# A change to a kernel

A Trainium2 kernel in raw Bass. Each change is traced through the code before it is run; then its result is given, and at the end why.

## The inputs

From the reference program:

~~~python
D_MODEL = 1024
BATCH = 1
SEQ = 2048
DEPTH = 1
MIX_WIDTH = D_MODEL
RET_WIDTH = MIX_WIDTH // 2
CONV_WIDTH = MIX_WIDTH - RET_WIDTH
RET_HEADS = 4
RET_HEAD_DIM = RET_WIDTH // RET_HEADS
CHUNK = 128
CONV_KERNEL = 31
MEM_LEN = 256
XATTN_HEADS = 4
XATTN_HEAD_DIM = D_MODEL // XATTN_HEADS
D_FF = 4 * D_MODEL
ROPE_THETA = 10000.0
EPS = 1e-6
IN_COLS = 4 * RET_WIDTH + 2 * CONV_WIDTH
kernel_name = "hybrid_retention_conformer_xattn_block"
_drawn_inputs = setup_inputs
def setup_inputs(seed: int = 0) -> dict:
    key = jax.random.key(seed)
    ks = jax.random.split(key, 24)
    f32 = jnp.float32
    def nrm(k, shape, scale):
        return jax.random.normal(k, shape, f32) * scale
    def gain(k, shape):
        return 1.0 + 0.05 * jax.random.normal(k, shape, f32)
    g0 = 1.0 - 2.0 ** (-5.0 - np.arange(RET_HEADS, dtype=np.float32))
    base_logit = jnp.asarray(np.log(g0) - np.log1p(-g0), f32)
    return {
        "x": jax.random.normal(ks[0], (BATCH, SEQ, D_MODEL), f32),
        "mem": jax.random.normal(ks[1], (BATCH, MEM_LEN, D_MODEL), f32),
        "positions": jnp.broadcast_to(jnp.arange(SEQ, dtype=jnp.int32), (BATCH, SEQ)),
        "mix_norm_w": gain(ks[2], (DEPTH, D_MODEL)),
        "w_in": nrm(ks[3], (DEPTH, D_MODEL, IN_COLS), D_MODEL ** -0.5),
        "ret_decay_f": base_logit[None] + 0.1 * jax.random.normal(ks[4], (DEPTH, RET_HEADS), f32),
        "ret_decay_b": base_logit[None] + 0.1 * jax.random.normal(ks[5], (DEPTH, RET_HEADS), f32),
        "ret_gn_w": gain(ks[6], (DEPTH, RET_WIDTH)),
        "ret_gn_b": nrm(ks[7], (DEPTH, RET_WIDTH), 0.02),
        "conv_w": nrm(ks[8], (DEPTH, CONV_KERNEL, 1, CONV_WIDTH), CONV_KERNEL ** -0.5),
        "conv_b": nrm(ks[9], (DEPTH, CONV_WIDTH), 0.02),
        "conv_ln_w": gain(ks[10], (DEPTH, CONV_WIDTH)),
        "conv_ln_b": nrm(ks[11], (DEPTH, CONV_WIDTH), 0.02),
        "w_out": nrm(ks[12], (DEPTH, MIX_WIDTH, D_MODEL), MIX_WIDTH ** -0.5),
        "xattn_norm_w": gain(ks[13], (DEPTH, D_MODEL)),
        "mem_norm_w": gain(ks[14], (DEPTH, D_MODEL)),
        "w_xq": nrm(ks[15], (DEPTH, D_MODEL, D_MODEL), D_MODEL ** -0.5),
        "w_xkv": nrm(ks[16], (DEPTH, D_MODEL, 2 * D_MODEL), D_MODEL ** -0.5),
        "w_xo": nrm(ks[17], (DEPTH, D_MODEL, D_MODEL), D_MODEL ** -0.5),
        "mlp_norm_w": gain(ks[18], (DEPTH, D_MODEL)),
        "w_ff1": nrm(ks[19], (DEPTH, D_MODEL, D_FF), D_MODEL ** -0.5),
        "w_ff2": nrm(ks[20], (DEPTH, D_FF, D_MODEL), D_FF ** -0.5),
        "final_norm_w": gain(ks[21], (D_MODEL,)),
    }
def setup_inputs(seed=0):
    import zlib
    import numpy as np
    out = dict(_drawn_inputs(seed))
    spreads = {}
    factors = {'ret_gn_w': 2.829,
     'ret_gn_b': 7.245,
     'conv_b': 3.812,
     'conv_ln_b': 6.903,
     'xattn_norm_w': 8.0,
     'mem_norm_w': 8.0,
     'mlp_norm_w': 6.601}
    for name, (base, spread) in spreads.items():
        noise = np.random.default_rng([zlib.crc32(name.encode()), seed]).standard_normal(out[name].shape)
        drawn = base * np.exp(spread * noise) if base else spread * noise
        out[name] = __import__('jax').numpy.asarray(drawn.astype(out[name].dtype))
    for name, factor in factors.items():
        out[name] = (out[name] * factor).astype(out[name].dtype)
    return out
~~~

## The kernel

This version passes the check below. Parts that the changes do not touch are left out, as marked.

~~~python
from contextlib import ExitStack
import numpy as np
import concourse.bass as bass
from concourse import mybir
F32 = mybir.dt.float32
F32R = mybir.dt.float32r
I32 = mybir.dt.int32
ALU = mybir.AluOpType
ACT = mybir.ActivationFunctionType
AX = mybir.AxisListType
P = 128
ROPE_THETA = 10000.0
# ... lines 13 to 15 left out
def build(nc, x, mem, positions, mix_norm_w, w_in, ret_decay_f, ret_decay_b, ret_gn_w, ret_gn_b,
          conv_w, conv_b, conv_ln_w, conv_ln_b, w_out, xattn_norm_w, mem_norm_w,
          w_xq, w_xkv, w_xo, mlp_norm_w, w_ff1, w_ff2, final_norm_w, rope_freq, out):
    S, D = x.shape[1], x.shape[2]
    M = mem.shape[1]
    KT = D // P
    NC = 512
    NS = S // NC
    HALF = S // 2
    NH = HALF // NC
    R = ret_gn_w.shape[1]
    CW = conv_b.shape[1]
    CT = CW // P
    TAPS = conv_w.shape[1]
    PAD = TAPS // 2
    HEADS = ret_decay_f.shape[1]
# ... lines 32 to 35 left out
    FF = w_ff1.shape[2]
    FG = FF // D
# ... lines 38 to 41 left out
    G_PROJ = G_MEM + KT
    PROJ = [("a", 16, 4), ("V", 0, 1), ("b", 20, 4), ("V", 1, 1), ("q", 0, 4), ("K", 0, 1),
            ("k", 4, 4), ("K", 1, 1), ("v", 8, 4), ("g", 12, 4)]
    GP = sum(b[2] for b in PROJ)
    BP = len(PROJ)
    CUM = [sum(b[2] for b in PROJ[:i]) for i in range(BP + 1)]
    G_HALF0 = G_PROJ + HEADS * GP
    G_XQ = NH * KT
    G_XO = G_XQ + XH * 8
    G_FF = G_XO + NH * KT
    G_PER_HALF = G_FF + FG * 2 * NH * KT
    J_HALF0 = HEADS * BP
    J_XQ, J_XO, J_FF = KT, 2 * KT, 3 * KT
    J_PER_HALF = J_FF + FG * 2 * KT
    N_PER_HALF = KT + FG * KT
    H_XQ, H_XO, H_FF = 16, 32, 48
    H_PER_HALF = H_FF + FG * 16
    Q_PER_HALF = 48
    xT_d = nc.dram_tensor("xT_d", [KT, P, NS, NC], F32).ap()
    proj_d = nc.dram_tensor("proj_d", [16, P, S], F32).ap()
    conv_d = nc.dram_tensor("conv_d", [CT, P, S], F32).ap()
    y_d = nc.dram_tensor("y_d", [KT, P, S], F32).ap()
# ... lines 64 to 67 left out
    with es:
        def sem(name):
            return es.enter_context(nc.semaphore(name))
        def alloc(stack, name, shape, dt):
            return stack.enter_context(nc.sbuf_tensor(name, shape, dt))
        wraw = alloc(es, "wraw", [P, 2, KT, P], F32)
        whi = alloc(es, "whi", [P, 2, KT, P], F32R)
        wlo = alloc(es, "wlo", [P, 2, KT, P], F32R)
        ident = alloc(es, "ident", [P, P], F32)
        mean_mat = alloc(es, "mean_mat", [P, P], F32)
        vec = alloc(es, "vec", [P, 60], F32)
# ... lines 79 to 89 left out
        V_MIX, V_MEM, V_XN, V_MLP, V_FIN, V_CB, V_LNW, V_LNB, V_GNW, V_GNB = 0, 8, 16, 24, 32, 40, 44, 48, 52, 56
        ps = es.enter_context(nc.psum_tensor("ps", [P, 8, NC], F32))
# ... lines 92 to 113 left out
        with ExitStack() as s2:
# ... lines 115 to 130 left out
            sg = b2("sg", (P, NS, NC))
            w1 = b2("w1", (P, 2, NC))
            cv = b2("cv", (P, CT, NC))
# ... lines 134 to 145 stand in the diff
            ssq = b3("ssq", (P, NH, NC))
# ... lines 147 to 152 stand in the diff
        vec_in, vec_mm, vec_ok = sem("vec_in"), sem("vec_mm"), sem("vec_ok")
        w_full = [sem("w_full0"), sem("w_full1")]
        w_scaled = sem("w_scaled")
        w_hi = sem("w_hi")
        w_ready = sem("w_ready")
        mm_done = sem("mm_done")
# ... lines 159 to 171 left out
        def released(eng, g):
            eng.wait_ge(bank_free, g + 1 + G0)
        def wait_alone(eng, which, value):
            eng.wait_ge(which, value)
            eng.sem_inc(passed, 1)
        def leave_phase(eng):
            eng.drain().then_inc(phase, 1)
        def end_phase(eng, n):
            leave_phase(eng)
            eng.wait_ge(phase, 5 * n)
# ... lines 182 to 187 left out
        r_q, r_k, q_rot, k_rot = sem("r_q"), sem("r_k"), sem("q_rotd"), sem("k_rotd")
        kt_mm, vt_mm, kt_ev, vt_ev = sem("kt_mm"), sem("vt_mm"), sem("kt_ev"), sem("vt_ev")
# ... lines 190 to 194 left out
        sgd, gate, y_st = sem("sgd"), sem("gate"), sem("y_st")
        c_in, c_me, c_cen, c_sq, c_va, c_std, c_rc, c_mul, c_aff, c_sig, c_out, c_st = (
            sem(n) for n in ("c_in", "c_me", "c_cen", "c_sq", "c_va", "c_std", "c_rc", "c_mul", "c_aff", "c_sig", "c_out", "c_st"))
        y_in = [sem(f"y_in{k}") for k in range(KT)]
        r_in = [sem(f"r_in{k}") for k in range(KT)]
        ysp_hi, ysp_lo = sem("ysp_hi"), sem("ysp_lo")
        hi_done, lo_done, z_up = sem("hi_done"), sem("lo_done"), sem("z_up")
        sq_done, ss_zero, ss_done = sem("sq_done"), sem("ss_zero"), sem("ss_done")
# ... lines 203 to 206 left out
        zf, f_tr, f_cp = sem("zf"), sem("f_tr"), sem("f_cp")
        f_st = [sem("f_st0"), sem("f_st1")]
        @block.sync
        def _(sp):
            def load_weights(j, slot, src):
                sp.wait_ge(w_ready, j + 1)
                sp.dma_start(wraw[:, slot, :, :], src.rearrange("(k p) m -> p k m", p=P)).then_inc(w_full[slot], 16)
# ... lines 214 to 259 left out
            sp.wait_ge(mm_done, G_PROJ + GP * (HEADS - 1) + CUM[8])
# ... lines 261 to 268 left out
            sp.wait_ge(mm_done, G_HALF0)
# ... lines 270 to 273 left out
                sp.wait_ge(st_st[n], 16 * 4 * HEADS)
            sp.wait_ge(acc_st, 16 * HEADS)
# ... lines 276 to 281 stand in the diff
            load_v(1)
            sp.wait_ge(q_rot, 1)
            load_q(1)
            for h in range(HEADS):
                if h + 1 < HEADS:
                    sp.wait_ge(gate, 4 * (h + 1))
                    load_g(h + 1)
                if h + 2 < HEADS:
                    sp.wait_ge(k_rot, h + 2)
                    load_k(h + 2)
                    sp.wait_ge(vt_mm, 4 * (h + 2))
# ... lines 293 to 298 stand in the diff
                sp.dma_start(conv_chunk(y_d[HEADS:HEADS + CT], h), cv[:, :, :]).then_inc(c_st, 16)
# ... lines 300 to 311 stand in the diff
                    for s in range(2):
                        load_weights(J + J_XQ + 2 * i + s, s, w_xq[0, :, bass.ds((2 * i + s) * P, P)])
                with sp.Fori(0, KT // 2) as i:
                    for s in range(2):
                        load_weights(J + J_XO + 2 * i + s, s, w_xo[0, :, bass.ds((2 * i + s) * P, P)])
                with sp.Fori(0, FG) as g:
                    with sp.Fori(0, KT // 2) as i:
                        for s in range(2):
                            load_weights(J + J_FF + 16 * g + 2 * i + s, s,
                                         w_ff1[0, :, bass.ds((KT * g + 2 * i + s) * P, P)])
                    with sp.Fori(0, KT // 2) as i:
                        for s in range(2):
                            load_weights(J + J_FF + 16 * g + KT + 2 * i + s, s,
                                         w_ff2[0, bass.ds(g * D, D), bass.ds((2 * i + s) * P, P)])
        @block.gpsimd
        def _(pool):
            pool.memset(ident[:, :], 0.0).then_inc(consts, 1)
# ... lines 329 to 340 left out
            def split_weights(j, full, slot, used, norm=None, count=None):
                pool.wait_ge(w_full[slot], full)
                if norm is not None:
                    pool.tensor_tensor(wraw[:, slot, :, :], wraw[:, slot, :, :],
                                       vec[:, norm:norm + KT].unsqueeze(2).to_broadcast([P, KT, P]),
                                       ALU.mult).then_inc(w_scaled, 1)
                    pool.wait_ge(w_scaled, count + 1)
                if used is not None:
                    wait_alone(pool, mm_done, used)
                pool.tensor_scalar(whi[:, slot, :, :], wraw[:, slot, :, :], 1.0, 0.0, ALU.mult, ALU.add).then_inc(w_hi, 1)
                pool.wait_ge(w_hi, j + 1)
                pool.tensor_tensor(wlo[:, slot, :, :], wraw[:, slot, :, :], whi[:, slot, :, :],
                                   ALU.subtract).then_inc(w_ready, 1)
# ... lines 354 to 387 left out
            def silu(h):
                for i in range(4):
                    pool.wait_ge(sgd, 4 * h + i + 1)
                    pool.tensor_tensor(sg[:, i, :], gb[:, i * NC:(i + 1) * NC], sg[:, i, :], ALU.mult).then_inc(gate, 1)
            def gated(h):
                for i in range(4):
                    pool.wait_ge(gate, 4 * h + i + 1)
# ... lines 395 to 401 left out
            pool.wait_ge(mm_done, G_HALF0)
            pool.wait_ge(bank_free, G_HALF0 + G0)
# ... lines 404 to 413 left out
            pool.wait_ge(l_qs, 32)
            pool.tensor_tensor(qsb[:, :], qsb[:, :], sin_t[:, :], ALU.mult).then_inc(p_qs, 1)
# ... lines 416 to 434 stand in the diff
                    for r in range(2):
                        used = G + (2 * (KT - 2 + r) + 2 if hh == 0 else G_XQ + 8 * (hh - 1) + 2 * r + 2)
                        split_weights(J + J_XQ + 2 * hh + r, L + 16 * (4 + hh), r, used, V_XN, N + 2 * hh + r)
                for s in range(2):
                    split_weights(J + J_XO + s, L + 16 * 8, s, G + G_XQ + 24 + 2 * s + 2)
                with pool.Fori(1, KT // 2) as i:
                    for s in range(2):
                        split_weights(J + J_XO + 2 * i + s, L + 16 * 8 + 16 * i, s, G + G_XO + 4 * i + 2 * s - 2)
                with pool.Fori(0, FG) as g:
                    with pool.Fori(0, KT // 2) as i:
                        for s in range(2):
                            split_weights(J + J_FF + 16 * g + 2 * i + s, L + 16 * 12 + 128 * g + 16 * i, s,
                                          G + G_FF + 32 * g + 4 * i + 2 * s - 2, V_MLP, N + KT + KT * g + 2 * i + s)
                    with pool.Fori(0, KT // 2) as i:
                        for s in range(2):
                            split_weights(J + J_FF + 16 * g + KT + 2 * i + s, L + 16 * 12 + 128 * g + 64 + 16 * i, s,
# ... lines 451 to 464 stand in the diff
            pe.wait_ge(consts, 10)
            pe.wait_ge(vec_in, 16 * 11)
            pe.transpose(ps[:, 4, 0:60], vrow[0:60, :], ident[0:60, 0:60]).then_inc(vec_mm, 1)
            pe.transpose(ps[:, 5, 0:TAPS * CT], trow[0:TAPS * CT, :],
                         ident[0:TAPS * CT, 0:TAPS * CT]).then_inc(vec_mm, 1)
            with pe.Fori(0, NS) as n:
                for k in range(KT):
# ... lines 472 to 474 left out
                    for t in range(4):
                        last = pe.transpose(ps[:, k % 4, t * P:(t + 1) * P],
                                            xt[:, k // 4, t, (k % 4) * P:(k % 4 + 1) * P], ident[:, :])
                    last.then_inc(mm_done, 1)
# ... lines 479 to 483 left out
            for k in range(KT):
                bank_ready(G_MEM + k)
                for t in range(2):
                    last = pe.transpose(ps[:, k % 4, t * P:(t + 1) * P], memt[:, t, k * P:(k + 1) * P], ident[:, :])
                last.then_inc(mm_done, 1)
# ... lines 489 to 492 left out
            with pe.Fori(0, HEADS) as c:
                for b, (kind, col, groups) in enumerate(PROJ):
# ... lines 495 to 502 left out
                    if b >= 2 and PROJ[b - 1][0] == "V":
# ... lines 504 to 506 left out
                        for t in range(2):
                            last = pe.transpose(ps[:, 6 + r, t * P:(t + 1) * P], kz[:, r, t * P:(t + 1) * P], ident[:, :])
                        last.then_inc(vt_mm0, 1)
            leave_phase(pe)
            def key_tokens(h):
                pe.wait_ge(k_rot, h + 1)
                for i in range(4):
                    for c in range(4):
                        cc = 4 * i + c
                        last = pe.transpose(ps[:, 4 + i, c * P:(c + 1) * P], k_rot_b[:, cc * P:(cc + 1) * P], ident[:, :])
                    last.then_inc(kt_mm, 1)
            def value_tokens(h):
                pe.wait_ge(l_v, 16 * h + 16)
                for i in range(4):
                    pe.wait_ge(kt_ev, 4 * h + i + 1)
                    for c in range(4):
                        cc = 4 * i + c
                        last = pe.transpose(ps[:, 4 + i, c * P:(c + 1) * P], vb[:, cc * P:(cc + 1) * P], ident[:, :])
                    last.then_inc(vt_mm, 1)
            def core(h):
# ... lines 527 to 530 left out
                for i in range(4):
                    for c in range(4):
                        cc = 4 * i + c
                        last = pe.matmul(ps[:, i, c * P:(c + 1) * P], k_tok[:, cc, :], v_f[:, cc, :], start=True, stop=True)
# ... lines 535 to 538 left out
                for i in reversed(range(4)):
                    for c in range(4):
                        cc = 4 * i + c
                        last = pe.matmul(ps[:, 4 + i, c * P:(c + 1) * P], k_tok[:, cc, :], v_b[:, cc, :], start=True, stop=True)
# ... lines 543 to 545 left out
                for i in range(4):
                    for c in range(4):
                        cc = 4 * i + c
                        last = pe.matmul(ps[:, i, c * P:(c + 1) * P], k_rot_b[:, cc * P:(cc + 1) * P],
# ... lines 550 to 553 left out
                for i in range(4):
                    pe.wait_ge(s_ev, 4 * h + i + 1)
                    for c in range(4):
# ... lines 557 to 560 left out
                        last = pe.matmul(o, st_b[:, cc, :], q_b[:, cc * P:(cc + 1) * P], start=False, stop=True)
# ... lines 562 to 565 left out
            def norms(h):
                pe.wait_ge(c_in, 16 * h + 16)
                pe.wait_ge(cen, 4 * h + 4)
                for c in range(CT):
                    last = pe.matmul(ps[:, 1, :], mean_mat[:, :], cv[:, c, :], start=(c == 0), stop=(c == CT - 1))
                last.then_inc(c_me, 1)
# ... lines 572 to 593 left out
            end_phase(pe, 2)
            def stats(h, count, first):
                pe.wait_ge(ss_done, 2 + count)
                if first is not None:
# ... lines 598 to 618 stand in the diff
                        for n in range(NH):
                            bank_ready(G + G_XQ + 8 * hh + 2 * r + n)
                            gemm(2 * r + n, r, lambda k: bhi[:, k, n, :], lambda k: blo[:, k, n, :], NC,
# ... lines 622 to 624 left out
                    def scores(t):
# ... lines 626 to 629 left out
                        for r in range(2):
                            a, b = (q[:, 6 + r, n, tt * P:(tt + 1) * P] for q in (ahi, alo))
                            pe.matmul(o, a, kh[:, r, 0, :], start=(r == 0), stop=False)
                            pe.matmul(o, a, kh[:, r, 1, :], start=False, stop=False)
                            last = pe.matmul(o, b, kh[:, r, 0, :], start=False, stop=(r == 1))
                        last.then_inc(sc_mm, 1)
                    pe.wait_ge(n_sq, 6 * h + 2)
                    scores(0)
                    for t in range(8):
# ... lines 639 to 642 left out
                        for m in range(2):
                            last = pe.transpose(ps[:, 6 + t % 2, m * P:(m + 1) * P], pr[:, t % 2, m * P:(m + 1) * P], ident[:, :])
                        last.then_inc(pt_mm, 1)
                        if t % 4 == 3:
                            n = t // 4
                            pe.wait_ge(pt_lo, T + t + 3)
                            for d in range(2):
                                bank_ready(G + G_XQ + 8 * hh + 4 + 2 * n + d)
                                o = ps[:, 2 * n + d, :]
                                for m in range(2):
                                    pe.matmul(o, vh[:, d, 0, m, :], pth[:, m, :], start=(m == 0), stop=False)
                                    pe.matmul(o, vh[:, d, 0, m, :], ptl[:, m, :], start=False, stop=False)
                                    last = pe.matmul(o, vh[:, d, 1, m, :], pth[:, m, :], start=False, stop=(m == 1))
                                last.then_inc(mm_done, 1)
                with pe.Fori(0, KT // 2) as i:
                    product(i, G + G_XO, J + J_XO, ahi, alo, lambda k: released(pe, G + G_XQ + 8 * (k // 2) + 6 + k % 2))
                stats(h, Q_PER_HALF * h + 32, lambda: pe.wait_ge(p_exp, 32 * h + 32 + 2))
                with pe.Fori(0, FG) as g:
                    with pe.Fori(0, KT // 2) as i:
                        product(i, G + G_FF + 32 * g, J + J_FF + 16 * g, bhi, blo,
                                lambda k: pe.wait_ge(lo_done, H + H_XO + 2 * k + 2))
                    with pe.Fori(0, KT // 2) as i:
# ... lines 665 to 680 stand in the diff
            for v in (mix_norm_w, mem_norm_w, xattn_norm_w, mlp_norm_w, final_norm_w.rearrange("(a n) -> a n", a=1),
                      conv_b, conv_ln_w, conv_ln_b, ret_gn_w, ret_gn_b):
                n = v.shape[1] // P
                act.dma_start(vrow[at:at + n, :], v.rearrange("a (k p) -> (a k) p", p=P)).then_inc(vec_in, 16)
                at += n
            act.dma_start(trow[0:TAPS * CT, :], conv_w.rearrange("a t b (c p) -> (a t b c) p", p=P)).then_inc(vec_in, 16)
            act.wait_ge(consts, 10)
            act.activation(junk[:, 0:1], eps[:, :], ACT.Copy).then_inc(p_exp, 2)
# ... lines 689 to 694 left out
            for n in range(NS):
                for k in range(KT):
                    g = KT * n + k
                    act.wait_ge(mm_done, g + 1)
                    if k % 4 == 3 and n + 1 < NS:
                        s = k // 4
                        act.dma_start(xt[:, s, :, :], xr[n + 1, :, :, s * (D // 2):(s + 1) * (D // 2)]).then_inc(x_in[s], 16)
                    act.activation(xhi[:, k, n, :], ps[:, k % 4, :], ACT.Copy).then_inc(hi0, 1)
                    act.wait_ge(ssq_done, g + 1)
                    act.activation(sq0[:, k % 2, :], ps[:, k % 4, :], ACT.Square).then_inc(sq0_done, 1)
            for n in range(NS):
                act.wait_ge(stat_mm, n + 1)
                act.activation(rs[:, n, :], ps[:, 4 + n, :], ACT.Sqrt, bias=eps[:, :], scale=P / D).then_inc(stat_sq, 1)
# ... lines 708 to 715 left out
            with act.Fori(0, HEADS) as c:
                G = G_PROJ + GP * c
# ... lines 718 to 787 left out
            def spreads(h):
# ... lines 789 to 793 left out
                for c in range(CT):
# ... lines 795 to 797 left out
                    act.activation(cv_w[:, c % 2, :], cv[:, c, :], ACT.Square).then_inc(c_sq, 1)
# ... lines 799 to 809 left out
            for i in range(4):
                act.wait_ge(kt_mm, i + 1)
                act.activation(k_tok[:, 4 * i:4 * i + 4, :].rearrange("p c d -> p (c d)"), ps[:, 4 + i, :], ACT.Copy).then_inc(kt_ev, 1)
            for i in range(4):
                act.wait_ge(vt_mm, i + 1)
                act.activation(v_tok[:, 4 * i:4 * i + 4, :].rearrange("p c d -> p (c d)"), ps[:, 4 + i, :], ACT.Copy).then_inc(vt_ev, 1)
# ... lines 816 to 823 left out
                conv_gates(h)
            gates(HEADS - 1)
# ... lines 826 to 850 stand in the diff
                            e = 4 * i + 2 * s + n
                            released(act, u + 4 * i + 2 * s + n)
                            act.activation(bhi[:, 2 * i + s, n, :], res[:, 2 * i + s, n, :], ACT.Copy).then_inc(hi_done, 1)
                            wait_alone(act, ss_done, qb + e + 1)
                            act.activation(sq[:, n, :], res[:, 2 * i + s, n, :], ACT.Square).then_inc(sq_done, 1)
                def norm_sqrt(count):
# ... lines 857 to 863 stand in the diff
                    T = 32 * h + 8 * hh
                    act.wait_ge(mm_done, G + G_XQ + 8 * hh)
                    act.dma_start(kh[:, :, :, :].bitcast(F32), k_d[bass.ds(2 * hh, 2)].rearrange("r p a m -> p r a m")).then_inc(kv_in, 16)
                    act.dma_start(vh[:, :, :, :, :].rearrange("p d a m k -> p d a (m k)").bitcast(F32),
                                  v_d[bass.ds(2 * hh, 2)].rearrange("r p a m -> p r a m")).then_inc(kv_in, 16)
                    for r in range(2):
                        for n in range(NH):
                            e = 4 * hh + 2 * r + n
                            released(act, G + G_XQ + 8 * hh + 2 * r + n)
                            act.activation(ahi[:, 6 + r, n, :], z[:, n, :], ACT.Copy).then_inc(hi_done, 1)
                    def o_high(n):
# ... lines 875 to 880 stand in the diff
                            act.activation(pr[:, t % 2, :], ps[:, 4 + t % 2, 0:M], ACT.Exp, bias=nb[:, t:t + 1],
                                           scale=XSCALE, accum_out=sm[:, t:t + 1]).then_inc(p_exp, 1)
                        if t >= 1:
                            u = t - 1
                            act.wait_ge(pt_mm, T + u + 1)
                            act.activation(pth[:, :, (u % 4) * P:(u % 4 + 1) * P],
                                           ps[:, 6 + u % 2, 0:M].rearrange("p (m k) -> p m k", m=2), ACT.Copy).then_inc(pt_hi, 1)
                        if t == 5:
                            o_high(0)
                        if t == 8:
                            o_high(1)
# ... lines 892 to 924 stand in the diff
            dve.memset(rsm[:, :], 0.0).then_inc(ssq_done, 1)
            dve.memset(junk[:, 3:4], 0.0).then_inc(bank_free, G0)
# ... lines 927 to 933 left out
            step(dve.tensor_scalar(lg[:, 2], lg[:, 1], 1.0, None, ALU.add), 2)
            step(dve.tensor_scalar(lg[:, 4], lg[:, 2], -1.0, None, ALU.add), 3)
            step(dve.tensor_tensor(lg[:, 4], lg[:, 1], lg[:, 4], ALU.subtract), 4)
# ... lines 937 to 943 left out
            dve.tensor_copy(vec[:, :], ps[:, 4, 0:60]).then_inc(vec_ok, 1)
            dve.wait_ge(vec_mm, 2)
            dve.tensor_copy(taps[:, :], ps[:, 5, 0:TAPS * CT]).then_inc(vec_ok, 1)
            with dve.Fori(0, NS) as n:
                for k in range(KT):
                    g = KT * n + k
                    dve.wait_ge(sq0_done, g + 1)
                    dve.tensor_tensor(xlo[:, k, n, :], ps[:, k % 4, :], xhi[:, k, n, :], ALU.subtract).then_inc(bank_free, 1)
# ... lines 952 to 969 left out
            with dve.Fori(0, HEADS) as c:
                G = G_PROJ + GP * c
# ... lines 972 to 1095 left out
            def norm(h, between=None):
# ... lines 1097 to 1115 left out
                for i in range(4):
                    dve.wait_ge(y_mul, 4 * h + i + 1)
                    dve.tensor_scalar(y_b[:, i, :], y_b[:, i, :], vec[:, bass.ds(V_GNW + h, 1)], vec[:, bass.ds(V_GNB + h, 1)],
                                      ALU.mult, ALU.add).then_inc(y_aff, 1)
                for c in range(CT):
                    dve.wait_ge(c_mul, CT * h + c + 1)
                    dve.tensor_scalar(cv[:, c, :], cv[:, c, :], vec[:, V_LNW + c:V_LNW + c + 1], vec[:, V_LNB + c:V_LNB + c + 1],
                                      ALU.mult, ALU.add).then_inc(c_aff, 1)
# ... lines 1124 to 1139 left out
                norm(h, lambda: weighted_values(h + 1))
            core(HEADS - 1)
            norm(HEADS - 1)
# ... lines 1143 to 1155 stand in the diff
                            e = 4 * i + 2 * s + n
                            m = 2 * i + s
                            dve.wait_ge(mm_done, g + e + 1)
                            dve.tensor_tensor(res[:, m, n, :], ps[:, 2 * s + n, :], res[:, m, n, :], ALU.add).then_inc(bank_free, 1)
                            dve.wait_ge(hi_done, hb + e + 1)
                            dve.tensor_tensor(blo[:, m, n, :], res[:, m, n, :], bhi[:, m, n, :], ALU.subtract).then_inc(lo_done, 1)
                            dve.wait_ge(sq_done, qb + e + 1)
                            dve.wait_ge(ss_done, qb + e + 1)
                            dve.tensor_tensor(ssq[:, n, :], ssq[:, n, :], sq[:, n, :], ALU.add).then_inc(ss_done, 1)
                def norm_recip(count):
                    for n in range(NH):
# ... lines 1167 to 1179 stand in the diff
                with dve.Fori(0, XH) as hh:
                    T = 32 * h + 8 * hh
                    for r in range(2):
                        for n in range(NH):
                            e = 2 * r + n
                            dve.wait_ge(mm_done, G + G_XQ + 8 * hh + e + 1)
                            dve.tensor_tensor(z[:, n, :], ps[:, e, :], rstd[:, n, :], ALU.mult).then_inc(bank_free, 1)
                            dve.wait_ge(hi_done, H + H_XQ + 4 * hh + e + 1)
                            dve.tensor_tensor(alo[:, 6 + r, n, :], z[:, n, :], ahi[:, 6 + r, n, :], ALU.subtract).then_inc(lo_done, 1)
# ... lines 1189 to 1193 left out
                    def o_low(n):
                        for d in range(2):
                            dve.wait_ge(o_hi, 16 * h + 4 * hh + 2 * n + d + 1)
                            dve.tensor_tensor(alo[:, 2 * hh + d, n, :], ps[:, 2 * n + d, :], ahi[:, 2 * hh + d, n, :],
                                              ALU.subtract).then_inc(bank_free, 1)
                    row_max(0)
                    for t in range(9):
# ... lines 1201 to 1205 left out
                        if t >= 1:
# ... lines 1207 to 1209 left out
                            dve.tensor_tensor(ptl[:, :, cols], ps[:, 6 + u % 2, 0:M].rearrange("p (m k) -> p m k", m=2),
                                              pth[:, :, cols], ALU.subtract).then_inc(pt_lo, 1)
# ... lines 1212 to 1215 left out
                        if t + 1 < 8:
                            row_max(t + 1)
                with dve.Fori(0, KT // 2) as i:
# ... lines 1219 to 1225 stand in the diff
                                e = 4 * i + 2 * s + n
                                gg = G + G_FF + 32 * g + e
                                dve.wait_ge(mm_done, gg + 1)
                                dve.tensor_tensor(z[:, n, :], ps[:, 2 * s + n, :], rstd[:, n, :], ALU.mult).then_inc(bank_free, 1)
                                released(dve, gg)
                                dve.scalar_tensor_tensor(out=z[:, n, :], in0=z[:, n, :], scalar=0.0, in1=z[:, n, :],
                                                         op0=ALU.max, op1=ALU.mult).then_inc(z_up, 1)
# ... lines 1233 to 1238 stand in the diff
                                e = 4 * i + 2 * s + n
                                m = 2 * i + s
# ... lines 1241 to 1260 stand in the diff
def kernel(**inputs):
    import concourse.bacc as _bacc
# ... lines 1263 to 1265 left out
    for name in _INS:
        a = np.ascontiguousarray(inputs[name])
        arrays[f"in_{name}"] = a
        args.append(nc.dram_tensor(f"in_{name}", a.shape, mybir.dt.from_np(a.dtype), kind="ExternalInput").ap())
# ... lines 1270 to 1277 left out
~~~

## The check

Each version is built for the chip and then run in the instruction-level simulator with its race detector on. The run must end, and the outputs must be finite and agree with the reference within bounds. A version can fail by a data race, a semaphore race, a deadlock, NaN or inf, wrong values, a read of memory that it has not written, or a refusal by the build. The simulator fills memory that was never written with NaN and refuses most reads of bytes that still belong to an earlier tile.

## Change 1, to the kernel above

~~~diff
--- before.py
+++ after.py
@@ -134,12 +134,19 @@
             cv_w = b2("cv_w", (P, 2, NC))
             cv_r = b2("cv_r", (P, NC))
         with ExitStack() as s3:
-            def b3(name, shape, dt=F32):
-                return alloc(s3, name, list(shape), dt)
-            ahi, alo, bhi, blo = (b3(n, (P, KT, NH, NC), F32R) for n in ("ahi", "alo", "bhi", "blo"))
+            def b3(name, shape, dt=F32, stack=s3):
+                return alloc(stack, name, list(shape), dt)
+            with ExitStack() as over:
+                y_stage = b3("y_stage", (P, KT, NH, NC), F32, over)
+            bhi, ahi, alo = (b3(n, (P, KT, NH, NC), F32R) for n in ("bhi", "ahi", "alo"))
+            with ExitStack() as over:
+                zfin = b3("zfin", (P, KT, NH, NC), F32, over)
+            blo = b3("blo", (P, KT, NH, NC), F32R)
             res = b3("res", (P, KT, NH, NC))
             kh = b3("kh", (P, 2, 2, M), F32R)
             vh = b3("vh", (P, 2, 2, 2, P), F32R)
+            with ExitStack() as over:
+                rows = b3("rows", (P, 2, D), F32, over)
             pth, ptl = b3("pth", (P, 2, NC), F32R), b3("ptl", (P, 2, NC), F32R)
             rstd = b3("rstd", (P, NH, NC))
             sq = b3("sq", (P, 2, NC))
@@ -147,6 +154,7 @@
             z = b3("z", (P, 2, NC))
             pr = b3("pr", (P, 2, M))
             mx, nb, sm, ri = (b3(n, (P, 8)) for n in ("mx", "nb", "sm", "ri"))
+            Y_ORDER = [4, 5, 6, 7, 0, 1, 2, 3]
         phase = sem("phase")
         passed = sem("passed")
         consts = sem("consts")
@@ -276,6 +284,8 @@
             leave_phase(sp)
             sp.wait_ge(phase, 5 * 1)
             load_conv(0)
+            for s in range(2):
+                load_weights(J_HALF0 + s, s, w_out[0, :, s * P:(s + 1) * P])
             sp.wait_ge(k_rot, 1)
             load_k(1)
             sp.wait_ge(vt_mm, 4)
@@ -293,6 +303,13 @@
                     load_v(h + 2)
                     sp.wait_ge(q_rot, h + 2)
                     load_q(h + 2)
+                if h + 1 == HEADS:
+                    sp.wait_ge(q_rot, HEADS)
+                    sp.wait_ge(vt_mm, 4 * HEADS)
+                    sp.wait_ge(gate, 4 * HEADS)
+                    sp.wait_ge(y_st, 16 * (HEADS - 1))
+                    for k in Y_ORDER[:KT - 1]:
+                        sp.dma_start(y_stage[:, k, :, :].rearrange("p a b -> p (a b)"), y_d[k, :, 0:HALF]).then_inc(y_in[k], 16)
                 sp.wait_ge(y_out, 4 * (h + 1))
                 sp.dma_start(y_d[h], y_b[:, :, :].rearrange("p a b -> p (a b)")).then_inc(y_st, 16)
                 sp.wait_ge(c_out, CT * (h + 1))
@@ -300,12 +317,14 @@
                 if h + 1 < HEADS:
                     sp.wait_ge(c_st, 16 * (h + 1))
                     load_conv(h + 1)
+            sp.wait_ge(y_st, 16 * HEADS)
+            k = Y_ORDER[KT - 1]
+            sp.dma_start(y_stage[:, k, :, :].rearrange("p a b -> p (a b)"), y_d[k, :, 0:HALF]).then_inc(y_in[k], 16)
             sp.wait_ge(c_st, 16 * HEADS)
-            sp.wait_ge(y_st, 16 * HEADS)
-            end_phase(sp, 2)
-            with sp.Fori(0, 2) as h:
+            leave_phase(sp)
+            for h in range(2):
                 J = J_HALF0 + J_PER_HALF * h
-                with sp.Fori(0, KT // 2) as i:
+                with sp.Fori(1 - h, KT // 2) as i:
                     for s in range(2):
                         load_weights(J + 2 * i + s, s, w_out[0, :, bass.ds((2 * i + s) * P, P)])
                 with sp.Fori(0, KT // 2) as i:
@@ -416,19 +435,21 @@
             pool.wait_ge(dec_act, 2 + 4 * HEADS)
             decayed_q(0)
             silu(0)
+            for s in range(2):
+                split_weights(J_HALF0 + s, 16 * (J_HALF0 // 2) + 16, s, G_HALF0)
             with pool.Fori(0, HEADS - 1) as h:
                 swapped(h + 1)
                 decayed_q(h + 1)
                 gated(h)
                 silu(h + 1)
             gated(HEADS - 1)
-            end_phase(pool, 2)
-            with pool.Fori(0, 2) as h:
+            leave_phase(pool)
+            for h in range(2):
                 J = J_HALF0 + J_PER_HALF * h
                 G = G_HALF0 + G_PER_HALF * h
                 N = J_HALF0 + N_PER_HALF * h
                 L = 16 * (J_HALF0 // 2) + 16 * (J_PER_HALF // 2) * h + 16
-                with pool.Fori(0, KT // 2) as i:
+                with pool.Fori(1 - h, KT // 2) as i:
                     for s in range(2):
                         split_weights(J + 2 * i + s, L + 16 * i, s, G + 4 * i + 2 * s - 2)
                 for hh in range(XH):
@@ -451,14 +472,14 @@
                                           G + G_FF + 32 * g + 16 + 4 * i + 2 * s - 2)
         @block.tensor
         def _(pe):
-            def gemm(bank, slot, hi, lo, n, before=None):
+            def gemm(bank, slot, hi, lo, n, before=None, order=range(KT)):
                 o = ps[:, bank, 0:n]
-                for k in range(KT):
+                for k in order:
                     if before is not None:
                         before(k)
-                    nc.tensor.matmul(o, whi[:, slot, k, :], hi(k), start=(k == 0), stop=False)
+                    nc.tensor.matmul(o, whi[:, slot, k, :], hi(k), start=(k == order[0]), stop=False)
                     nc.tensor.matmul(o, whi[:, slot, k, :], lo(k), start=False, stop=False)
-                    last = nc.tensor.matmul(o, wlo[:, slot, k, :], hi(k), start=False, stop=(k == KT - 1))
+                    last = nc.tensor.matmul(o, wlo[:, slot, k, :], hi(k), start=False, stop=(k == order[-1]))
                 last.then_inc(mm_done, 1)
             def bank_ready(g):
                 pe.wait_ge(bank_free, g + 1)
@@ -598,21 +619,26 @@
                     first()
                 for n in range(NH):
                     pe.matmul(ps[:, 4 + n, :], mean_mat[:, :], ssq[:, n, :], start=True, stop=True).then_inc(n_mm, 1)
-            with pe.Fori(0, 2) as h:
+            for h in range(2):
                 G = G_HALF0 + G_PER_HALF * h
                 J = J_HALF0 + J_PER_HALF * h
                 H = H_PER_HALF * h
-                def product(i, g, j, hi, lo, ready):
+                def product(i, g, j, hi, lo, ready, order=range(KT)):
                     for s in range(2):
                         pe.wait_ge(w_ready, j + 2 * i + s + 3)
                         for n in range(NH):
                             bank_ready(g + 4 * i + 2 * s + n)
                             gemm(2 * s + n, s, lambda k: hi[:, k, n, :], lambda k: lo[:, k, n, :], NC,
-                                 ready if s == 0 and n == 0 else None)
-                wait_alone(pe, f_cp, 16 * h)
-                with pe.Fori(0, KT // 2) as i:
-                    product(i, G, J, ahi, alo, lambda k: pe.wait_ge(ysp_lo, KT * h + k + 1))
-                stats(h, Q_PER_HALF * h + 16, None)
+                                 ready if s == 0 and n == 0 else None, order)
+                def mix(i, h=h, ready=None):
+                    product(i, G_HALF0 + G_PER_HALF * h, J_HALF0 + J_PER_HALF * h, ahi, alo, ready, Y_ORDER)
+                def split_done(k, h=h):
+                    pe.wait_ge(ysp_lo, KT * h + Y_ORDER.index(k) + 1)
+                if h == 0:
+                    mix(0, ready=split_done)
+                with pe.Fori(1, KT // 2) as i:
+                    mix(i)
+                stats(h, Q_PER_HALF * h + 16, (lambda: pe.wait_ge(f_cp, 16 * h)) if h else None)
                 with pe.Fori(0, XH) as hh:
                     for r in range(2):
                         pe.wait_ge(w_ready, J + J_XQ + 2 * hh + r + 3)
@@ -665,16 +691,20 @@
                         product(i, G + G_FF + 32 * g + 16, J + J_FF + 16 * g + KT, ahi, alo,
                                 lambda k: pe.wait_ge(lo_done, H + H_FF + 16 * g + 2 * k + 2))
                 stats(h, Q_PER_HALF * h + 48, lambda: pe.wait_ge(n_sq, 6 * h + 4))
+                if h == 0:
+                    mix(0, 1, lambda k: pe.wait_ge(ysp_lo, KT + Y_ORDER.index(k) + 1))
                 pe.wait_ge(n_sq, 6 * h + 6)
-                released(pe, G + G_PER_HALF - 1)
                 for n in range(NH):
-                    pe.wait_ge(f_cp, 16 * h + 8 * n)
-                    for k in range(KT):
-                        pe.wait_ge(zf, 16 * h + 8 * n + k + 1)
-                        for t in range(4):
-                            last = pe.transpose(ps[:, 2 * t + k // 4, (k % 4) * P:(k % 4 + 1) * P],
-                                                z[:, k % 2, t * P:(t + 1) * P], ident[:, :])
-                        last.then_inc(f_tr, 1)
+                    pe.wait_ge(zf, 16 * h + (16 if h == 0 else 8 * n + 8))
+                    for t in range(4):
+                        f = 8 * h + 4 * n + t
+                        if f >= 2:
+                            pe.wait_ge(f_cp, 2 * f - 2)
+                        for k in range(KT):
+                            last = pe.transpose(ps[:, 4 + 2 * (t % 2) + k // 4, (k % 4) * P:(k % 4 + 1) * P],
+                                                zfin[:, k, n, t * P:(t + 1) * P], ident[:, :])
+                            if k % 4 == 3:
+                                last.then_inc(f_tr, 1)
         @block.scalar
         def _(act):
             at = 0
@@ -826,25 +856,20 @@
             spreads(HEADS - 1)
             conv_gates(HEADS - 1)
             end_phase(act, 2)
-            with act.Fori(0, 2) as h:
+            for h in range(2):
                 G = G_HALF0 + G_PER_HALF * h
                 H = H_PER_HALF * h
                 Q = Q_PER_HALF * h
-                act.wait_ge(zf, 16 * h)
-                act.wait_ge(mm_done, G)
-                for k in range(KT):
-                    act.dma_start(res[:, k, :, :].rearrange("p a b -> p (a b)"),
-                                  y_d[k, :, bass.ds(h * HALF, HALF)]).then_inc(y_in[k], 16)
-                for k in range(KT):
-                    act.wait_ge(y_in[k], 16 * h + 16)
-                    act.activation(ahi[:, k, :, :], res[:, k, :, :], ACT.Copy).then_inc(ysp_hi, 1)
-                    if k:
-                        act.wait_ge(ysp_lo, KT * h + k)
-                        act.dma_start(res[:, k - 1, :, :], xT_d[k - 1, :, bass.ds(2 * h, 2), :]).then_inc(r_in[k - 1], 16)
-                act.wait_ge(ysp_lo, KT * h + KT)
-                act.dma_start(res[:, KT - 1, :, :], xT_d[KT - 1, :, bass.ds(2 * h, 2), :]).then_inc(r_in[KT - 1], 16)
-                for s in range(2):
-                    act.wait_ge(f_st[s], 128 * h)
+                def split_high(h):
+                    for k in Y_ORDER:
+                        act.wait_ge(y_in[k], 16 * h + 16)
+                        act.activation(ahi[:, k, :, :], y_stage[:, k, :, :], ACT.Copy).then_inc(ysp_hi, 1)
+                def load_residual(k, h):
+                    act.dma_start(res[:, k, :, :], xT_d[k, :, bass.ds(2 * h, 2), :]).then_inc(r_in[k], 16)
+                if h == 0:
+                    for k in range(KT):
+                        load_residual(k, 0)
+                    split_high(0)
                 def residual(i, u, hb, qb):
                     for s in range(2):
                         for n in range(NH):
@@ -857,7 +882,7 @@
                     for n in range(NH):
                         act.wait_ge(n_mm, 6 * h + count + n + 1)
                         act.activation(rstd[:, n, :], ps[:, 4 + n, :], ACT.Sqrt, bias=eps[:, :], scale=P / D).then_inc(n_sq, 1)
-                with act.Fori(0, KT // 2) as i:
+                with act.Fori(h, KT // 2) as i:
                     residual(i, G, H, Q)
                 norm_sqrt(0)
                 with act.Fori(0, XH) as hh:
@@ -875,6 +900,9 @@
                         for d in range(2):
                             act.wait_ge(mm_done, G + G_XQ + 8 * hh + 4 + 2 * n + d + 1)
                             act.activation(ahi[:, 2 * hh + d, n, :], ps[:, 2 * n + d, :], ACT.Copy).then_inc(o_hi, 1)
+                    for slot in range(2):
+                        if h:
+                            act.wait_ge(f_st[slot], 64)
                     for t in range(9):
                         if t < 8:
                             act.wait_ge(nb_done, T + t + 1)
@@ -892,33 +920,50 @@
                 with act.Fori(0, KT // 2) as i:
                     residual(i, G + G_XO, H + H_XO, Q + 16)
                 norm_sqrt(2)
-                with act.Fori(0, FG) as g:
+                def hidden_high(g):
                     with act.Fori(0, KT // 2) as i:
                         for s in range(2):
                             for n in range(NH):
                                 e = 4 * i + 2 * s + n
                                 act.wait_ge(z_up, 64 * h + 16 * g + e + 1)
                                 act.activation(ahi[:, 2 * i + s, n, :], z[:, n, :], ACT.Copy).then_inc(hi_done, 1)
-                for k in range(KT):
-                    for n in range(NH):
-                        e = 2 * k + n
-                        if k == 0:
-                            released(act, G + G_PER_HALF - 1)
-                        act.wait_ge(ss_done, Q + 32 + e + 1)
-                        act.activation(sq[:, n, :], res[:, k, n, :], ACT.Square).then_inc(sq_done, 1)
+                with act.Fori(0, FG - 1) as g:
+                    hidden_high(g)
+                hidden_high(FG - 1)
+                if h == 0:
+                    act.wait_ge(mm_done, G + G_FF + 32 * (FG - 1) + 16)
+                    for k in Y_ORDER:
+                        act.dma_start(y_stage[:, k, :, :].rearrange("p a b -> p (a b)"), y_d[k, :, HALF:S]).then_inc(y_in[k], 16)
+                with act.Fori(0, KT // 2) as i:
+                    for s in range(2):
+                        for n in range(NH):
+                            e = 4 * i + 2 * s + n
+                            released(act, G + G_FF + 32 * (FG - 1) + 16 + e)
+                            wait_alone(act, ss_done, Q + 32 + e + 1)
+                            act.activation(sq[:, n, :], res[:, 2 * i + s, n, :], ACT.Square).then_inc(sq_done, 1)
+                if h == 0:
+                    act.wait_ge(mm_done, G + G_PER_HALF)
+                    split_high(1)
                 norm_sqrt(4)
+                if h == 0:
+                    for k in range(KT):
+                        act.wait_ge(zf, 2 * k + 2)
+                        load_residual(k, 1)
                 for n in range(NH):
-                    act.wait_ge(f_tr, 16 * h + 8 * n + 8)
-                    for b in range(8):
-                        act.wait_ge(f_st[b % 2], 128 * h + 64 * n + 16 * (b // 2))
-                        if n == b == 0:
-                            act.wait_ge(ss_done, Q + 48 + 2)
-                        act.activation(sq[:, b % 2, :], ps[:, b, :], ACT.Copy).then_inc(f_cp, 1)
-                        act.wait_ge(f_cp, 16 * h + 8 * n + b + 1)
-                        act.dma_start(out[0, bass.ds(h * HALF + n * NC + (b // 2) * P, P), (b % 2) * NC:(b % 2 + 1) * NC],
-                                      sq[:, b % 2, :]).then_inc(f_st[b % 2], 16)
+                    for t in range(4):
+                        f = 8 * h + 4 * n + t
+                        if f >= 2:
+                            act.wait_ge(f_st[f % 2], 16 * (f // 2))
+                        for b in range(2):
+                            act.wait_ge(f_tr, 2 * f + b + 1)
+                            act.activation(rows[:, t % 2, b * NC:(b + 1) * NC], ps[:, 4 + 2 * (t % 2) + b, :], ACT.Copy).then_inc(f_cp, 1)
+                        act.wait_ge(f_cp, 2 * f + 2)
+                        at = h * HALF + n * NC + t * P
+                        act.dma_start(out[0, at:at + P, :], rows[:, t % 2, :]).then_inc(f_st[t % 2], 16)
+                if h == 0:
+                    residual(0, G_HALF0 + G_PER_HALF, H_PER_HALF, Q_PER_HALF)
             for s in range(2):
-                act.wait_ge(f_st[s], 256)
+                act.wait_ge(f_st[s], 128)
         @block.vector
         def _(dve):
             dve.memset(rs[:, :, :], 0.0).then_inc(ssq_done, 1)
@@ -1143,13 +1188,16 @@
             end_phase(dve, 2)
             dve.memset(junk[:, 4:5], 0.0).then_inc(ss_done, 2)
             dve.memset(junk[:, 5:6], 0.0).then_inc(pt_lo, 2)
-            with dve.Fori(0, 2) as h:
+            for h in range(2):
                 G = G_HALF0 + G_PER_HALF * h
                 H = H_PER_HALF * h
                 Q = Q_PER_HALF * h
-                for k in range(KT):
-                    dve.wait_ge(ysp_hi, KT * h + k + 1)
-                    dve.tensor_tensor(alo[:, k, :, :], res[:, k, :, :], ahi[:, k, :, :], ALU.subtract).then_inc(ysp_lo, 1)
+                def split_low(h):
+                    for j, k in enumerate(Y_ORDER):
+                        dve.wait_ge(ysp_hi, KT * h + j + 1)
+                        dve.tensor_tensor(alo[:, k, :, :], y_stage[:, k, :, :], ahi[:, k, :, :], ALU.subtract).then_inc(ysp_lo, 1)
+                if h == 0:
+                    split_low(0)
                 def residual(i, g, hb, qb):
                     for s in range(2):
                         for n in range(NH):
@@ -1167,13 +1215,16 @@
                         dve.wait_ge(n_sq, 6 * h + count + n + 1)
                         dve.reciprocal(rstd[:, n, :], rstd[:, n, :]).then_inc(n_rc, 1)
                     dve.wait_ge(n_rc, 6 * h + count + 2)
-                def zero_sums(count):
+                def zero_sums(count, h=h):
                     dve.memset(ssq[:, :, :], 0.0).then_inc(ss_zero, 1)
                     wait_alone(dve, ss_zero, 3 * h + count + 1)
-                zero_sums(0)
-                for k in range(KT):
-                    wait_alone(dve, r_in[k], 16 * h + 16)
-                with dve.Fori(0, KT // 2) as i:
+                def first_sums(h):
+                    zero_sums(0, h)
+                    for k in range(KT):
+                        wait_alone(dve, r_in[k], 16 * h + 16)
+                if h == 0:
+                    first_sums(0)
+                with dve.Fori(h, KT // 2) as i:
                     residual(i, G, H, Q)
                 norm_recip(0)
                 zero_sums(1)
@@ -1219,7 +1270,7 @@
                     residual(i, G + G_XO, H + H_XO, Q + 16)
                 norm_recip(2)
                 zero_sums(2)
-                with dve.Fori(0, FG) as g:
+                def hidden(g):
                     with dve.Fori(0, KT // 2) as i:
                         for s in range(2):
                             for n in range(NH):
@@ -1233,6 +1284,7 @@
                                 dve.wait_ge(hi_done, H + H_FF + 16 * g + e + 1)
                                 dve.tensor_tensor(alo[:, 2 * i + s, n, :], z[:, n, :], ahi[:, 2 * i + s, n, :],
                                                   ALU.subtract).then_inc(lo_done, 1)
+                def add_hidden(g, squares):
                     with dve.Fori(0, KT // 2) as i:
                         for s in range(2):
                             for n in range(NH):
@@ -1241,20 +1293,26 @@
                                 gg = G + G_FF + 32 * g + 16 + e
                                 dve.wait_ge(mm_done, gg + 1)
                                 dve.tensor_tensor(res[:, m, n, :], ps[:, 2 * s + n, :], res[:, m, n, :], ALU.add).then_inc(bank_free, 1)
-                for k in range(KT):
-                    for n in range(NH):
-                        e = 2 * k + n
-                        dve.wait_ge(sq_done, Q + 32 + e + 1)
-                        dve.wait_ge(ss_done, Q + 32 + e + 1)
-                        dve.tensor_tensor(ssq[:, n, :], ssq[:, n, :], sq[:, n, :], ALU.add).then_inc(ss_done, 1)
+                                if squares:
+                                    dve.wait_ge(sq_done, Q + 32 + e + 1)
+                                    dve.wait_ge(ss_done, Q + 32 + e + 1)
+                                    dve.tensor_tensor(ssq[:, n, :], ssq[:, n, :], sq[:, n, :], ALU.add).then_inc(ss_done, 1)
+                with dve.Fori(0, FG - 1) as g:
+                    hidden(g)
+                    add_hidden(g, False)
+                hidden(FG - 1)
+                add_hidden(FG - 1, True)
+                if h == 0:
+                    split_low(1)
                 norm_recip(4)
-                for n in range(NH):
-                    for k in range(KT):
-                        e = 8 * n + k
-                        if e >= 2:
-                            dve.wait_ge(f_tr, 16 * h + e - 1)
-                        dve.scalar_tensor_tensor(out=z[:, k % 2, :], in0=res[:, k, n, :], scalar=vec[:, V_FIN + k:V_FIN + k + 1],
-                                                 in1=rstd[:, n, :], op0=ALU.mult, op1=ALU.mult).then_inc(zf, 1)
+                tiles = [(k, n) for k in range(KT) for n in range(NH)] if h == 0 else [(k, n) for n in range(NH) for k in range(KT)]
+                for k, n in tiles:
+                    dve.scalar_tensor_tensor(out=zfin[:, k, n, :], in0=res[:, k, n, :], scalar=vec[:, V_FIN + k:V_FIN + k + 1],
+                                             in1=rstd[:, n, :], op0=ALU.mult, op1=ALU.mult).then_inc(zf, 1)
+                if h == 0:
+                    first_sums(1)
+                    dve.wait_ge(f_tr, 16)
+                    residual(0, G_HALF0 + G_PER_HALF, H_PER_HALF, Q_PER_HALF)
 _INS = ['x', 'mem', 'positions', 'mix_norm_w', 'w_in', 'ret_decay_f', 'ret_decay_b', 'ret_gn_w', 'ret_gn_b',
         'conv_w', 'conv_b', 'conv_ln_w', 'conv_ln_b', 'w_out', 'xattn_norm_w', 'mem_norm_w',
         'w_xq', 'w_xkv', 'w_xo', 'mlp_norm_w', 'w_ff1', 'w_ff2', 'final_norm_w']
~~~

### Trace

1. Diff in order.
- Allocation: `y_stage` takes the first 32 KiB of s3 and is freed, so `bhi` takes the same bytes. `zfin` does the same over `blo`, and `rows` (8 KiB) over `pth`+`ptl`. `Y_ORDER` is new.
- sp: two weight loads in phase 2; seven `y_stage` loads at h=3, the eighth after `y_st`; `leave_phase` replaces `end_phase`; Python `h`; `Fori(1 - h, ..)`.
- pool: two early splits and `leave_phase`; the first loop starts at 1-h.
- pe: `order` in `gemm`; `mix(0)` of half 1 moves ahead of half 0's output transposes; those use banks 4-7, `zf`, `f_cp`, `f_tr`.
- act: `split_high`, `load_residual`, squares per tile, `rows` stores on `f_st`, half 1's `residual(0)` in half 0's tail.
- dve: `split_low`, `first_sums`, `hidden`/`add_hidden`, `zfin`, `residual(0)` early.

2. Space. `y_stage` is 8·2·512·4 = 32768 bytes, the size of each of bhi, ahi, alo and blo. `rows` is 2·1024·4 = 8192 and pth, ptl are 4096 each. The overlays are exact and s3 has the same total.

3. Early weights. J_HALF0 = 4·10 = 40. sp waits `w_ready` 41 and 42. A consumer of split j waits j+3, so 41 and 42 mean splits 38 and 39 are done, and both belong to phase 1. Pool waits `w_full` at 16·20+16, the same as L at i=0, then mm_done G_HALF0, which ends phase 1's products. whi and wlo lie in `es`, outside the overlays. Later, i=1 in half 0 uses G+2+2s: the two groups of `mix(0)` per slot. In half 1, i=0 uses G-2 and G, the closing groups of FF2. Each j is loaded and split once.

4. Are the first y loads early for DRAM? At h=3 sp has passed `c_st` 48, so conv chunks 0 to 2 have landed; columns 0:1024 need chunks 0 and 1, taking `conv_chunk` as the 512-column chunk its name says. y_d[0..2] need `y_st` 48, which is waited. k=3 waits `y_st` 64. The Trainium skill's DMA page says only the full semaphore count orders a dependent DMA, and these are full counts.

5. Early for SBUF? `y_stage` covers the first 32 KiB of s2, whose first tiles are in left-out lines. The waits are q_rot 4, vt_mm 16 and gate 16. They match the guards of load_q, load_v and load_g; vt_mm 16 implies k_rot 4, since `value_tokens` follows `key_tokens` on PE. gate 16 also puts pool past decayed_q(3), which precedes silu(3). Which tiles lie there cannot be confirmed from the print. Liveness: load_g(3), load_v(3), load_q(3) and load_conv(3) were issued by the end of h=2, so none of the waits needs sp's h=3 stores.

6. Leaving without waiting: sp next touches wraw only, and pool wraw, whi, wlo and vec. act, dve and pe still use `end_phase`, so their s3 accesses follow all five increments. Can phase value 5 be met by a phase-2 increment? Each engine leaves phase 2 only after work that needs sp's `load_conv` and act's `gates`, and both stand behind those engines' waits for 5.

7. Half 0 start. act loads res, then converts y_stage in order 4..7,0..3; `ysp_hi` rises 1..8. dve waits j+1 and writes alo; pe waits index(k)+1. `start=(k == order[0])` starts the group at k=4 and `stop` falls at k=3: bits are cleared once per bank.

8. Refill of y_stage for half 1. The bytes are bhi. act waits mm_done G+G_FF+96+16, after FF1 of g=3, bhi's last reader on PE. dve's reads of bhi precede the lo_done that FF1 waits for. y_d's second half was complete before sp left phase 2. y_in reaches 32, issued after act had consumed 16.

9. split_high(1) writes ahi after mm_done G+G_PER_HALF, when FF2 has finished. dve writes alo after ysp_hi 9.., so it inherits this. pe's `mix(0, 1)` waits ysp_lo 9..16 and bank_free for G1..G1+3, which add_hidden(3) supplies. Could the three engines cycle? act needs only DMA and mm_done; dve needs act; pe has already issued stats, so n_mm arrives for `norm_sqrt(4)`. No cycle.

10. Squares. e=0 in half 0: act waits `released` for that tile, then ss_done 33; dve waits sq_done 33 and ss_done 33. Count 34 stands after 32 adds plus the initial 2. At e=15 the total is 50, and stats wait 50. sq and ssq slots are two apart, and the lagged wait covers them. The removed wait on all of FF2 is replaced by one per tile.

11. zfin over blo. FF1 of g=3 is done, since dve waited its mm_done. In half 0 tiles go k outer, so zf 2k+2 frees res[:, k], and act reloads it after that. res values are complete for dve because sq_done follows act's read after bank_free. rstd is covered by `n_rc`. pe waits zf 16 in half 0, and 24 then 32 in half 1, where n is outer.

12. Output banks. f uses 4+2(t%2)+b. f=0,1: `n_sq` 6 frees banks 4 and 5; 6 and 7 were read before the PT products, through pt_hi/pt_lo. f=2 waits f_cp 2; f=7 waits 12; f=15 waits 28. f_tr rises to 2f+1 at k=3 and 2f+2 at k=7, matching act's `2 * f + b + 1`; PE may write one bank while act reads another. Half 1 stats reuse banks 4 and 5 after f_cp 16. `mix` uses banks 0-3, disjoint. The PSUM page's bank-collision rule is met.

13. rows. f=2 waits f_st[0] 16; f=9 waits f_st[1] 64; each slot has 8 stores, final 128. pth in half 1 is preceded by f_st 64 for both slots. ptl's dve write should follow pt_hi, but its wait is in lines 1207-1209, left out; it reads pth, which needs that order anyway. DMA waits f_cp 2f+2, so both halves of the row are written.

14. Half 1's first residual. dve: zero_sums(0, 1) waits ss_zero 4 after three earlier ones; ssq's PE read ended before n_sq 6. r_in waits 32. `f_tr` 16 frees zfin before blo is written. act writes bhi only after `released`, which dve gives after split_low(1). hi_done base 112 = 48+64, ss_done base 48. Fori(1, 4) follows on act, dve and pe: e=4 onward, no tile twice. dve waits for f_tr, pe for f_cp, act for zf already given: it moves. rstd is rewritten only after stats(1, 16), which needs later dve adds.

15. Closures: `mix` binds h by default, `zero_sums` takes h, and the rest run in their own iteration. All operands are SBUF or allowed PSUM reads; no GpSimd operand in PSUM.

16. Weighing: no fault was found in the printed lines. The riskiest new access is sp's early DMA into `y_stage` over phase-2 tiles, closed by `sp.wait_ge(gate, 4 * HEADS)` with the q_rot and vt_mm waits, as far as the layout is visible. A race there is the leading alternative. The forecast is a pass.

Verdict before the run: it passes the check (chance of passing: 82 in 100).

### Result

The version passed the check.

## Why change 1 passed

A near version deadlocked:

~~~text
DeadlockException: Deadlock detected!
simulate(): machine quiescent with 38 timeline(s) still parked — deadlock:
  core 0 I-1493: parked on SemWait { wait: SyncWait { sync_type: semaphore, id: 111, ant_name: Some("mm_done"), wait_mode: sem_ge_reg, wait_value: None, wait_reg: Some("Pool_tmp_1490") }, receive_overhead_ns: 8 }
  core 0 I-4202: parked on SemWait { wait: SyncWait { sync_type: semaphore, id: 246, ant_name: Some("f_cp"), wait_mode: sem_ge_imm, wait_value: Some(2), wait_reg: None }, receive_overhead_ns: 29 }
~~~

From that version to this one:

~~~diff
--- before.py
+++ after.py
@@ -950,5 +950,4 @@
                         act.wait_ge(zf, 2 * k + 2)
                         load_residual(k, 1)
-                    residual(0, G_HALF0 + G_PER_HALF, H_PER_HALF, Q_PER_HALF)
                 for n in range(NH):
                     for t in range(4):
@@ -962,4 +961,6 @@
                         at = h * HALF + n * NC + t * P
                         act.dma_start(out[0, at:at + P, :], rows[:, t % 2, :]).then_inc(f_st[t % 2], 16)
+                if h == 0:
+                    residual(0, G_HALF0 + G_PER_HALF, H_PER_HALF, Q_PER_HALF)
             for s in range(2):
                 act.wait_ge(f_st[s], 128)
~~~

The easiest place to break is the turn from half 0 to half 1, where three in-order streams wait on each other. On the vector engine `dve.wait_ge(f_tr, 16)` stands before `residual(0, G_HALF0 + G_PER_HALF, H_PER_HALF, Q_PER_HALF)`. `f_tr` reaches 16 only when PE finishes f=7, and PE passes `pe.wait_ge(f_cp, 2 * f - 2)` at f=2 only after act has made two output copies. Act's own `residual(0, ...)` first calls `released(...)` on `bank_free`, whose counts for half 1's first tiles only dve's residual supplies.

This version puts act's `residual(0, ...)` after the output loop. The copies come first, `f_tr` reaches 16, dve releases the banks and act proceeds.

The near version called it before that loop. Act waited for dve, dve for `f_tr` 16, PE for `f_cp` 2, and `f_cp` 2 needed act. The message names the last link: a wait on `f_cp` with `wait_value: Some(2)`, PE's wait at f=2. The Pool wait on `mm_done` is likely a bystander, a weight split whose products PE never reached. The act and dve waits are not among the printed lines and follow from the code. The rule, that each engine passes its waits in program order, comes from the code and the message.

The trace in hindsight. The forecast was right. Step 14 decided it, with the counts of step 12: "dve waits for f_tr, pe for f_cp, act for zf already given: it moves". It does not state that act's `residual(0, ...)` comes after the output copies, the one fact on which "it moves" depends. Recounted: f=2 waits `f_cp` 2, f=7 waits 12, and `f_tr` reaches 16 at the end of f=7. Step 5 rested on left-out tile lines for the early `y_stage` loads, and step 13 on a left-out wait before the `ptl` write. The pass settles both for the simulator; chip behaviour is not run.

To carry over. When work of the next iteration is pulled into the tail of the previous one on several engines, list each engine's waits in program order and follow the ring; an early consumer must stand after the copies that its producer indirectly needs.
